# Scheduling of the Strassen right-operand sums and hi/lo splits in the mix phase, through the hand-over to the MLP input phase

A Trainium2 kernel in Tile, reviewed for correctness before it was run.

## The reference

~~~python
import math
import jax, jax.numpy as jnp
from jax import lax
import numpy as np
D_MODEL = 1024
BATCH = 1
SEQ = 2048
DEPTH = 1
D_MIX = D_MODEL
HEAD_DIM = 64
ATT_WIDTH = D_MIX // 2
N_Q_HEADS = ATT_WIDTH // HEAD_DIM
N_KV_HEADS = 2
Q_WIDTH = N_Q_HEADS * HEAD_DIM
KV_WIDTH = N_KV_HEADS * HEAD_DIM
HY_WIDTH = D_MIX - ATT_WIDTH
HY_ORDER = 2
IN_PROJ_WIDTH = Q_WIDTH + 2 * KV_WIDTH + (HY_ORDER + 1) * HY_WIDTH
D_FF = 4 * D_MODEL
GRID_W = 64
Q_BLOCK = 128
ROPE_THETA = 10000.0
SHORT_CONV = 3
FILTER_EMB = 33
FILTER_HIDDEN = 64
N_DIRS = 2
N_FILT = HY_ORDER * N_DIRS * HY_WIDTH
SHORT_DECAY_PCT = 0.3
LONG_DECAY_PCT = 1.5
DECAY_TARGET = 1e-2
EPS = 1e-6
kernel_name = 'hymba_attn_hyena_encoder'
def rms_norm(x, g):
    xf = x.astype(jnp.float32)
    y = xf * lax.rsqrt(jnp.mean(xf * xf, axis=-1, keepdims=True) + EPS)
    return (y * g.astype(jnp.float32)).astype(x.dtype)
def axial_rope_tables(seq_len):
    rows = seq_len // GRID_W
    row = jnp.repeat(jnp.arange(rows, dtype=jnp.float32), GRID_W)
    col = jnp.tile(jnp.arange(GRID_W, dtype=jnp.float32), rows)
    half = HEAD_DIM // 2
    inv_freq = ROPE_THETA ** (-jnp.arange(0, half, 2, dtype=jnp.float32) / half)
    ang_r = row[:, None] * inv_freq[None, :]
    ang_c = col[:, None] * inv_freq[None, :]
    return (jnp.cos(ang_r), jnp.sin(ang_r), jnp.cos(ang_c), jnp.sin(ang_c))
def _rotate(x, cos, sin):
    x1, x2 = jnp.split(x, 2, axis=-1)
    cos = cos[None, :, None, :]
    sin = sin[None, :, None, :]
    return jnp.concatenate([x1 * cos - x2 * sin, x2 * cos + x1 * sin], axis=-1)
def apply_axial_rope(x, cos_r, sin_r, cos_c, sin_c):
    xf = x.astype(jnp.float32)
    half = HEAD_DIM // 2
    out = jnp.concatenate([_rotate(xf[..., :half], cos_r, sin_r),
                           _rotate(xf[..., half:], cos_c, sin_c)], axis=-1)
    return out.astype(x.dtype)
def block_attention(q, k, v):
    b, seq_len = q.shape[0], q.shape[1]
    n_blocks = seq_len // Q_BLOCK
    group = N_Q_HEADS // N_KV_HEADS
    scale = HEAD_DIM ** -0.5
    qb = q.reshape(b, n_blocks, Q_BLOCK, N_KV_HEADS, group, HEAD_DIM).transpose(1, 0, 2, 3, 4, 5)
    def one_block(q_blk):
        s = jnp.einsum('bqkgd,bskd->bkgqs', q_blk, k, preferred_element_type=jnp.float32) * scale
        p = jax.nn.softmax(s, axis=-1).astype(v.dtype)
        return jnp.einsum('bkgqs,bskd->bqkgd', p, v)
    o = lax.map(one_block, qb)
    return o.transpose(1, 0, 2, 3, 4, 5).reshape(b, seq_len, Q_WIDTH)
def short_conv(u, w, bias):
    c = u.shape[-1]
    y = lax.conv_general_dilated(u, w[:, None, :], window_strides=(1,), padding=[(1, 1)],
                                 dimension_numbers=('NWC', 'WIO', 'NWC'), feature_group_count=c)
    return y + bias
def hyena_filters_freq(seq_len, w1, b1, w2, b2, w3, b3, w4, freq, deltas):
    f32 = jnp.float32
    w1, b1, w2, b2, w3, b3, w4, freq, deltas = [a.astype(f32) for a in (w1, b1, w2, b2, w3, b3, w4, freq, deltas)]
    t = jnp.linspace(0.0, 1.0, seq_len, dtype=f32)[:, None]
    bands = (FILTER_EMB - 1) // 2
    w_ang = 2.0 * math.pi * jnp.arange(seq_len, dtype=f32) / seq_len
    band_f = jnp.linspace(1e-4, bands - 1, bands, dtype=f32)
    ang = w_ang[:, None] * band_f[None, :]
    z = jnp.concatenate([t, jnp.cos(ang), -jnp.sin(ang)], axis=-1)
    h = jnp.sin(freq * (z @ w1 + b1))
    h = jnp.sin(freq * (h @ w2 + b2))
    h = jnp.sin(freq * (h @ w3 + b3))
    h = h @ w4
    h = h * jnp.exp(-t * jnp.abs(deltas)[None, :])
    h = h.reshape(seq_len, HY_ORDER, N_DIRS, HY_WIDTH)
    fwd = h[:, :, 0]
    bwd = h[:, :, 1]
    taps = jnp.concatenate([fwd, jnp.zeros((1, HY_ORDER, HY_WIDTH), f32), bwd[:0:-1]], axis=0)
    taps = taps / jnp.sum(jnp.abs(taps), axis=0, keepdims=True)
    return jnp.fft.rfft(taps, axis=0)
def fft_long_conv(z, taps_f):
    seq_len = z.shape[1]
    zf = jnp.fft.rfft(z.astype(jnp.float32), n=2 * seq_len, axis=1)
    return jnp.fft.irfft(zf * taps_f[None], n=2 * seq_len, axis=1)[:, :seq_len]
def hyena_mixer(u, conv_w, conv_b, w1, b1, w2, b2, w3, b3, w4, freq, deltas, skip_d):
    seq_len = u.shape[1]
    uc = short_conv(u, conv_w, conv_b)
    v, x1, x2 = jnp.split(uc, HY_ORDER + 1, axis=-1)
    taps_f = hyena_filters_freq(seq_len, w1, b1, w2, b2, w3, b3, w4, freq, deltas)
    zz = v.astype(jnp.float32)
    gates = (x1, x2)
    for n in range(HY_ORDER):
        conv = fft_long_conv(zz, taps_f[:, n]) + skip_d[n].astype(jnp.float32) * zz
        zz = gates[n].astype(jnp.float32) * conv
    return zz.astype(u.dtype)
def setup_inputs(seed: int = 0) -> dict:
    key = jax.random.key(seed)
    ks = jax.random.split(key, 24)
    f32 = jnp.float32
    def nrm(k, shape, scale):
        return jax.random.normal(k, shape, f32) * scale
    def gain(k, shape):
        return 1.0 + 0.02 * jax.random.normal(k, shape, f32)
    min_decay = math.log(DECAY_TARGET) / LONG_DECAY_PCT
    max_decay = math.log(DECAY_TARGET) / SHORT_DECAY_PCT
    base = jnp.tile(jnp.linspace(min_decay, max_decay, HY_WIDTH, dtype=f32), HY_ORDER * N_DIRS)
    return {
        'x': jax.random.normal(ks[0], (BATCH, SEQ, D_MODEL), f32),
        'norm1_g': gain(ks[1], (DEPTH, D_MODEL)),
        'w_in': nrm(ks[2], (DEPTH, D_MODEL, IN_PROJ_WIDTH), D_MODEL ** -0.5),
        'q_norm_g': gain(ks[3], (DEPTH, HEAD_DIM)),
        'k_norm_g': gain(ks[4], (DEPTH, HEAD_DIM)),
        'hy_conv_w': nrm(ks[5], (DEPTH, SHORT_CONV, (HY_ORDER + 1) * HY_WIDTH), SHORT_CONV ** -0.5),
        'hy_conv_b': nrm(ks[6], (DEPTH, (HY_ORDER + 1) * HY_WIDTH), 0.02),
        'filt_w1': nrm(ks[7], (DEPTH, FILTER_EMB, FILTER_HIDDEN), FILTER_EMB ** -0.5),
        'filt_b1': nrm(ks[8], (DEPTH, FILTER_HIDDEN), 0.02),
        'filt_w2': nrm(ks[9], (DEPTH, FILTER_HIDDEN, FILTER_HIDDEN), FILTER_HIDDEN ** -0.5),
        'filt_b2': nrm(ks[10], (DEPTH, FILTER_HIDDEN), 0.02),
        'filt_w3': nrm(ks[11], (DEPTH, FILTER_HIDDEN, FILTER_HIDDEN), FILTER_HIDDEN ** -0.5),
        'filt_b3': nrm(ks[12], (DEPTH, FILTER_HIDDEN), 0.02),
        'filt_w4': nrm(ks[13], (DEPTH, FILTER_HIDDEN, N_FILT), FILTER_HIDDEN ** -0.5),
        'filt_freq': gain(ks[14], (DEPTH, FILTER_HIDDEN)),
        'filt_deltas': base[None, :] + 0.05 * jax.random.normal(ks[15], (DEPTH, N_FILT), f32),
        'hy_skip_d': nrm(ks[16], (DEPTH, HY_ORDER, HY_WIDTH), 0.1),
        'attn_out_g': gain(ks[17], (DEPTH, ATT_WIDTH)),
        'hy_out_g': gain(ks[18], (DEPTH, HY_WIDTH)),
        'w_out': nrm(ks[19], (DEPTH, D_MIX, D_MODEL), D_MIX ** -0.5),
        'norm2_g': gain(ks[20], (DEPTH, D_MODEL)),
        'w_mlp_in': nrm(ks[21], (DEPTH, D_MODEL, D_FF), D_MODEL ** -0.5),
        'w_mlp_out': nrm(ks[22], (DEPTH, D_FF, D_MODEL), D_FF ** -0.5),
        'final_g': gain(ks[23], (D_MODEL,)),
    }
def reference(x, norm1_g, w_in, q_norm_g, k_norm_g, hy_conv_w, hy_conv_b,
              filt_w1, filt_b1, filt_w2, filt_b2, filt_w3, filt_b3, filt_w4,
              filt_freq, filt_deltas, hy_skip_d, attn_out_g, hy_out_g, w_out,
              norm2_g, w_mlp_in, w_mlp_out, final_g):
    b, seq_len = x.shape[0], x.shape[1]
    cos_r, sin_r, cos_c, sin_c = axial_rope_tables(seq_len)
    h = x
    for i in range(DEPTH):
        a = rms_norm(h, norm1_g[i])
        proj = a @ w_in[i]
        q, k, v, u = jnp.split(proj, [Q_WIDTH, Q_WIDTH + KV_WIDTH, Q_WIDTH + 2 * KV_WIDTH], axis=-1)
        q = rms_norm(q.reshape(b, seq_len, N_Q_HEADS, HEAD_DIM), q_norm_g[i])
        k = rms_norm(k.reshape(b, seq_len, N_KV_HEADS, HEAD_DIM), k_norm_g[i])
        v = v.reshape(b, seq_len, N_KV_HEADS, HEAD_DIM)
        q = apply_axial_rope(q, cos_r, sin_r, cos_c, sin_c)
        k = apply_axial_rope(k, cos_r, sin_r, cos_c, sin_c)
        att = block_attention(q, k, v)
        hy = hyena_mixer(u, hy_conv_w[i], hy_conv_b[i], filt_w1[i], filt_b1[i], filt_w2[i],
                         filt_b2[i], filt_w3[i], filt_b3[i], filt_w4[i], filt_freq[i],
                         filt_deltas[i], hy_skip_d[i])
        mix = jnp.concatenate([rms_norm(att, attn_out_g[i]), rms_norm(hy, hy_out_g[i])], axis=-1)
        h = h + mix @ w_out[i]
        m = rms_norm(h, norm2_g[i])
        h = h + jnp.square(jax.nn.relu(m @ w_mlp_in[i])) @ w_mlp_out[i]
    return rms_norm(h, final_g)
_drawn_inputs = setup_inputs
def setup_inputs(seed=0):
    import zlib
    import numpy as np
    out = dict(_drawn_inputs(seed))
    spreads = {}
    factors = {'q_norm_g': 4.568,
     'k_norm_g': 5.837,
     'filt_b1': 6.413,
     'filt_b2': 4.687,
     'filt_b3': 4.311,
     'filt_freq': 7.416,
     'attn_out_g': 5.562,
     'hy_out_g': 5.521,
     'norm2_g': 3.893,
     'final_g': 2.906}
    for name, (base, spread) in spreads.items():
        noise = np.random.default_rng([zlib.crc32(name.encode()), seed]).standard_normal(out[name].shape)
        drawn = base * np.exp(spread * noise) if base else spread * noise
        out[name] = __import__('jax').numpy.asarray(drawn.astype(out[name].dtype))
    for name, factor in factors.items():
        out[name] = (out[name] * factor).astype(out[name].dtype)
    return out
~~~

## The kernel before

This version read memory that it had not written, or went out of bounds:

~~~text
RuntimeError: Attempt to read data for sbuf tensor ml5_15988 (id: 2370) accessed memory that's potentially conflicting with
  - t2_15281 (line 1284, 
~~~

Parts that the change does not touch are left out, as marked.

~~~python
import math
from contextlib import ExitStack
from itertools import chain, islice
import numpy as np
import concourse.bass as bass
import concourse.tile as tile
from concourse import mybir
from concourse.masks import make_identity
F32 = mybir.dt.float32
F32R = mybir.dt.float32r
I32 = mybir.dt.int32
AF = mybir.ActivationFunctionType
ALU = mybir.AluOpType
AX = mybir.AxisListType
PSUM = bass.MemoryType.PSUM
DRAM = bass.MemoryType.DRAM
P = 128
SEQ = 2048
DM = 1024
NT = SEQ // P
ND = DM // P
HD = 64
NQ = 8
NKV = 2
G = NQ // NKV
QW = NQ * HD
HYW = 512
DFF = 4096
NF = DFF // 256
EPS = 1e-6
RSQRT_BITS = float(0x5F3759DF)
# ... lines 32 to 35 left out
def setup(tc, ctx, a):
# ... lines 37 to 39 left out
    k.cpool = ctx.enter_context(tc.tile_pool(name="cpool", bufs=1))
    k.dram = ctx.enter_context(tc.tile_pool(name="dram", bufs=1, space=DRAM))
    k.ident = k.cpool.tile([P, P], F32, name="ident")
    make_identity(nc, k.ident)
    k.identr = k.cpool.tile([P, P], F32R, name="identr")
    nc.vector.tensor_copy(out=k.identr[:], in_=k.ident[:])
    k.norm = k.cpool.tile([P, 4], F32, name="norm")
    aligned(k.cpool, 64)
    k.q_d = k.dram.tile([NQ, P, SEQ], F32, name="q_d")
    k.k_d = k.dram.tile([NKV, 2, P, SEQ], F32, name="k_d")
    k.v_d = k.dram.tile([NT, P, NKV, HD], F32, name="v_d")
    k.aT_d = k.dram.tile([2, DM, SEQ], F32, name="aT_d")
    k.att_d = k.dram.tile([SEQ, QW], F32, name="att_d")
    k.h_d = k.dram.tile([SEQ, DM], F32, name="h_d")
    k.taps_d = k.dram.tile([2, HYW, 2 * SEQ], F32, name="taps_d")
    k.F_d = k.dram.tile([2, 17, P, 2, HYW], F32, name="F_d")
    k.z_d = k.dram.tile([HYW, SEQ], F32, name="z_d")
    k.zp_d = k.dram.tile([2, HYW, SEQ], F32, name="zp_d")
    k.n2_d = k.dram.tile([HYW], F32, name="n2_d")
    k.uw_d = k.dram.tile([3 * HYW // P, P, 2, ND, P], F32, name="uw_d")
    k.h2_d = k.dram.tile([SEQ, DM], F32, name="h2_d")
    k.mo_d = k.dram.tile([7, P, 4, 512], F32, name="mo_d")
    k.H_d = k.dram.tile([7, NF, 2, P, 512], F32, name="H_d")
    k.u_d = k.dram.tile([3 * HYW, SEQ], F32, name="u_d")
    return k
def aligned(pool, n):
    pool.tile([P, n // 4], F32, name="gap", bufs=1)
def sbuf(k, name, bufs=1, **kw):
    return k.tc.tile_pool(name=name, bufs=bufs, reuse_waits="tile", **kw)
class Banks:
    def __init__(self, k, name, single, double=()):
# ... lines 71 to 73 left out
        self.cm = k.tc.tile_pool(name=name, bufs=1, space=PSUM, reuse_waits="tile")
# ... lines 75 to 79 left out
    def get(self, tag, name, dtype=F32):
        shape = [P, 2, 512] if tag in self.double else [P, 512]
        return self.pool.tile(shape, dtype, name=name, tag=tag, bufs=self.bufs[tag])
def rstd_steps(k, pool, ssq, n, width, name, got):
    nc = k.nc
    y = pool.tile([P, width], F32, name=name + "y")
    r = pool.tile([P, width], F32, name=name, bufs=2)
    e = pool.tile([P, width], F32, name=name + "e")
# ... lines 88 to 94 left out
    nc.vector.scalar_tensor_tensor(out=r[:], in0=e[:], scalar=1.5, in1=r[:], op0=ALU.add, op1=ALU.mult)
    got.append(r)
def rstd_from_root(*args):
    got = []
# ... lines 99 to 125 left out
XL, FL = 1, 3
def qkv_proj(k, pa, ps, side):
    nc, a = k.nc, k.a
    x, w_in = a["x"][0], a["w_in"][0]
    root = pa.tile([P, 1], F32, name="root", bufs=1)
    nc.vector.memset(root[:], 1.0)
    nc.scalar.activation(out=root[:], in_=root[:], func=AF.Sqrt)
    k.g1 = k.cpool.tile([P, ND], F32, name="g1")
    nc.scalar.dma_start(out=k.g1[:], in_=a["norm1_g"][0].rearrange("(d p) -> p d", p=P),
                        allow_slow_non_contiguous=True)
    unit = pa.tile([P, HD], F32, name="unit", bufs=1)
    nc.gpsimd.memset(unit[:], 0.0)
    nc.gpsimd.memset(unit[:, 0:1], 1.0)
    W = QW + 2 * NKV * HD
    wh = pa.tile([P, ND, W], F32R, name="wh", bufs=1)
    wl = pa.tile([P, ND, W], F32R, name="wl", bufs=1)
    def load_w(c0, c1):
        for d in range(ND):
            raw = pa.tile([P, c1 - c0], F32, name=f"wraw{c0}", bufs=2)
# ... lines 145 to 148 left out
    def load_x(t):
        xt = pa.tile([P, DM], F32, name="xt", bufs=2)
        nc.sync.dma_start(out=xt[:], in_=x[t * P:(t + 1) * P, :])
        return xt
    def normed(t, xt):
        xs = pa.tile([P, DM], F32, name="xs", bufs=XL + 1)
        ssq = pa.tile([P, 1], F32, name="ssq")
# ... lines 156 to 159 left out
    def turned(t, xs):
        hi = pa.tile([P, ND, P], F32R, name="ah", bufs=2)
        lo = pa.tile([P, ND, P], F32R, name="al", bufs=2)
# ... lines 163 to 177 left out
    NH = NQ + NKV
    def taken(t, oq, okv):
        y = pa.tile([P, NH, HD], F32, name="y", bufs=2)
        nc.scalar.copy(out=y[:, :NQ], in_=oq[:].rearrange("p (h e) -> p h e", e=HD))
        nc.scalar.copy(out=y[:, NQ:], in_=okv[:, :P].rearrange("p (h e) -> p h e", e=HD))
        v = pa.tile([P, NKV, HD], F32, name="v")
        nc.scalar.copy(out=v[:], in_=okv[:, P:2 * P].rearrange("p (h e) -> p h e", e=HD))
        nc.sync.dma_start(out=k.v_d[t], in_=v[:])
        z = pa.tile([P, NH, HD], F32, name="z", bufs=2)
        nc.scalar.activation(out=z[:, :NQ], in_=oq[:].rearrange("p (h e) -> p h e", e=HD), func=AF.Square)
        nc.scalar.activation(out=z[:, NQ:], in_=okv[:, :P].rearrange("p (h e) -> p h e", e=HD), func=AF.Square)
        cs = pa.tile([P, 2, HD], F32, name="cs", bufs=2)
        nc.sync.dma_start(out=cs[:], in_=a["rope"][t * P:(t + 1) * P])
        for i, s in enumerate((slice(0, NQ), slice(NQ, NH))):
            n = s.stop - s.start
            nc.gpsimd.tensor_mul(out=y[:, s], in0=y[:, s], in1=qkg[:, i:i + 1].to_broadcast([P, n, HD]))
        w = pa.tile([P, NH, HD], F32, name="w", bufs=2)
        nc.gpsimd.tensor_mul(out=w[:], in0=y[:], in1=cs[:, 0:1].to_broadcast([P, NH, HD]))
        return y, z, w, cs
    def norm_rope(t, y, z, w, cs):
        ss = pa.tile([P, NH], F32, name="ss")
# ... lines 199 to 201 left out
        zv = z[:].rearrange("p h (a b e) -> p h a b e", a=2, b=2)
        sv = cs[:, 1].rearrange("p (a b e) -> p a b e", a=2, b=2)
        for ax in range(2):
            for b in range(2):
# ... lines 206 to 209 left out
        hl = pa.tile([P, NH, 2, HD], F32R, name="hl", bufs=FL)
# ... lines 211 to 213 left out
    def twice(hl):
        kk = pa.tile([P, NKV, 2, 2, HD], F32R, name="kk", bufs=FL - 1)
# ... lines 216 to 219 left out
    def finish(t, hl, kk, g):
# ... lines 221 to 224 left out
        qs = pa.tile([P, 4, P], F32R, name="qs", bufs=3)
# ... lines 226 to 237 left out
    qkg = pa.tile([P, 2, HD], F32, name="qkg", bufs=1)
# ... lines 239 to 271 left out
def u_proj(k, pu, ps):
# ... lines 273 to 275 left out
    H, NB = 512, 4
    cw = pu.tile([P, 3, nct], F32, name="cw", bufs=1)
    nc.sync.dma_start(out=cw[:], in_=a["hy_conv_w"][0].rearrange("w (c p) -> p w c", p=P),
                      allow_slow_non_contiguous=True)
    cb = pu.tile([P, nct], F32, name="cb", bufs=1)
    nc.sync.dma_start(out=cb[:], in_=a["hy_conv_b"][0].rearrange("(c p) -> p c", p=P),
                      allow_slow_non_contiguous=True)
    edge = pu.tile([P, nct, 2], F32, name="edge", bufs=1)
    aligned(pu, 64)
    def load_a(b, d):
        t = pu.tile([P, 2, H], F32R, name="aT", bufs=ND)
        nc.sync.dma_start(out=f32(t[:]), in_=k.aT_d[:, d * P:(d + 1) * P, b * H:(b + 1) * H].rearrange("a p t -> p a t"))
        return t
    def load_w(b, ct):
        w = pu.tile([P, 2, ND, P], F32R, name="uw", bufs=2)
# ... lines 291 to 294 left out
        raw = pu.tile([P, ND, P], F32, name="uraw", bufs=2)
# ... lines 296 to 313 left out
    for b in range(NB):
        last = b == NB - 1
        for ct in range(nct):
# ... lines 317 to 320 left out
            u = pu.tile([P, H + 3], F32, name="u", bufs=2)
# ... lines 322 to 342 left out
            y = pu.tile([P, H + 1], F32, name="uy", bufs=2)
# ... lines 344 to 350 left out
def load_k(k, pool, kv, b, bufs):
    c = []
    for part in range(2):
        t = pool.tile([P, 512], F32R, name="kt", bufs=bufs)
        k.nc.sync.dma_start(out=f32(t[:]), in_=k.k_d[kv, part, :, b * 512:(b + 1) * 512])
        c.append(t)
    return c
def load_q(k, n):
    kv, t = n // NT, n % NT
    q = k.early.tile([P, G, P], F32R, name="q", bufs=3)
    q2 = k.early.tile([P, G, P], F32R, name="q2", bufs=3)
# ... lines 362 to 365 left out
def load_v(k, pool, half):
    v = pool.tile([P, NT // 2, NKV, HD], F32, name="vt", bufs=1)
# ... lines 368 to 370 left out
def attention(k, a1, ps, side):
    nc = k.nc
    fold = a1.tile([P, 96], F32, name="fold", bufs=1)[:, :HD + 1]
# ... lines 374 to 376 left out
    one = a1.tile([P, P], F32, name="one", bufs=1)
    nc.vector.memset(one[:], 1.0)
    ones = a1.tile([P, P], F32R, name="ones", bufs=1)
    nc.vector.tensor_copy(out=ones[:], in_=one[:])
    def peak(u, i):
# ... lines 382 to 384 left out
        if i == 0:
            u.top = a1.tile([P, G, 4], F32, name="top", bufs=2)
        nc.vector.tensor_reduce(out=u.top[:, h, b:b + 1], in_=s[:], axis=AX.X, op=ALU.max, negate=True)
        if i == 15:
            low = a1.tile([P, 16], F32, name="low", bufs=2)[:, :G]
            nc.vector.tensor_reduce(out=low, in_=u.top[:], axis=AX.X, op=ALU.min)
            u.diag = a1.tile([P, G, P], F32R, name="diag", bufs=2)
# ... lines 392 to 397 left out
    def weights(u, j):
# ... lines 399 to 403 left out
        p = a1.tile([P, 512], F32, name="p", bufs=PB)
        nc.scalar.activation(out=p[:], in_=s[:], func=AF.Exp)
        if j == 0:
            u.p0 = p
            u.sum = a1.tile([P, 512], F32, name="sum", bufs=2)
        elif j < 15:
            nc.gpsimd.tensor_add(out=u.sum[:], in0=u.p0[:] if j == 1 else u.sum[:], in1=p[:])
        else:
            u.os = [a1.tile([P, 512], F32, name="os", bufs=OSB) for i in range(2)]
# ... lines 413 to 416 left out
    def weighted(u, j, p):
# ... lines 418 to 421 left out
        if j == 15:
            for i in range(2):
                nc.scalar.copy(out=u.os[i][:HD], in_=u.o[i * HD:(i + 1) * HD])
            u.both = a1.tile([P, 512], F32, name="ob", bufs=1)
            nc.gpsimd.tensor_add(out=u.both[:], in0=u.os[0][:], in1=u.os[1][:])
    def finish(u):
# ... lines 428 to 431 left out
        r = a1.tile([P, 16], F32, name="r", bufs=2)[:, :G]
        nc.vector.reciprocal(out=r, in_=fv[:, :, HD])
        ao = a1.tile([P, G, HD], F32, name="ao", bufs=2)
# ... lines 435 to 437 left out
    def begin(n):
# ... lines 439 to 443 left out
        if n == 0:
            vt.append(load_v(k, a1, 1))
        if 0 < n < NT and n % 3 == 0 and n // 3 <= 3:
            kt[1, n // 3 - 1] = load_k(k, a1, 1, n // 3 - 1, 10)
# ... lines 448 to 456 left out
    for step in range(-AHEAD, total + FIN + 1):
        if 0 <= step < total:
            hold.append(weights(units[step // 16], step % 16))
        if step == 16 * NT - 12:
            kt[1, 3] = load_k(k, k.early, 1, 3, 4)
        i = step + AHEAD
        if i < total:
            if i % 16 == 0:
                units.append(begin(i // 16))
            peak(units[i // 16], i % 16)
        if i >= SH + 16 and (i - SH) % 16 == 0 and i - SH <= total:
# ... lines 468 to 483 left out
LAG, RUN = 2, 8
AHEAD = 22
SH = 2
PB = 14
RATE = 1.0
MA, MB = 1, 6
START = 0
FIN = 3
OSB = 2
UW_VEC = 0, 1, 2, 3, 4, 5, 6, 7
NOP = 8
NRAW = 4
def mix_weights(k, pool, part):
    nc, a = k.nc, k.a
    wo, raws = [], []
    for c in range(4):
        r0 = (4 * part + c) * P
        raw = pool.tile([P, DM], F32, name="oraw", tag="raw", bufs=NRAW)
        (nc.scalar if part else nc.sync).dma_start(out=raw[:], in_=a["w_out"][0, r0:r0 + P, :])
        raws.append(raw)
    yield
    for c, raw in enumerate(raws):
        g = k.go[:, 4 * part + c:4 * part + c + 1]
        hi, lo = (k.wa.tile([P, DM], F32R, name="wo", tag="op", bufs=NOP) for _ in range(2))
        nc.scalar.mul(out=hi[:], in_=raw[:], mul=g)
        nc.vector.scalar_tensor_tensor(out=lo[:], in0=raw[:], scalar=g, in1=f32(hi[:]),
                                       op0=ALU.mult, op1=ALU.subtract)
        wo.append((hi, lo))
        yield wo
def mix_setup(k, pool):
    nc, a = k.nc, k.a
    k.go = k.wa.tile([P, 8], F32, name="go")
# ... lines 516 to 520 left out
    k.hssq = k.wa.tile([P, NT], F32, name="hssq")
# ... lines 522 to 524 left out
def operand_parts(k, src):
    hi = k.wa.tile([P, 4, P], F32R, name="oh", bufs=2)
    lo = k.wa.tile([P, 4, P], F32R, name="ol", bufs=2)
# ... lines 528 to 530 left out
def att_operands(k, ps, t, got):
    nc = k.nc
    ax = k.wa.tile([P, QW], F32, name="mx", bufs=2)
# ... lines 534 to 536 left out
    sq = k.wa.tile([P, 4, P], F32, name="sq")
    ssq = k.wa.tile([P, 16], F32, name="assq", bufs=2)[:, :1]
    nc.scalar.activation(out=sq[:].rearrange("p c t -> p (c t)"), in_=ax[:], func=AF.Square, accum_out=ssq)
    tp = ps.get("s", "at")
    for c in range(4):
        nc.tensor.transpose(tp[:, c * P:(c + 1) * P], ax[:, c * P:(c + 1) * P], k.ident[:])
    yield
    got.extend(operand_parts(k, tp[:].rearrange("p (c t) -> p c t", t=P)))
    yield from rstd_steps(k, k.wa, ssq, QW, 1, "ar", got)
def hy_load(k, n, t):
    first = n < 2
    parts = []
    for i in range(2):
        name = "mx" if n % 3 == 2 else ("oh", "ol")[i]
        p = k.wa.tile([P, 4, P], F32R, name=name, bufs=2)
        src = k.zp_d[i, :, t * P:(t + 1) * P].rearrange("(c p) t -> p c t", p=P)
        for c in range(4 if first else 1):
            cs = slice(c, c + 1) if first else slice(0, 4)
            k.nc.sync.dma_start(out=f32(p[:, cs]), in_=src[:, cs])
        parts.append(p)
    return parts
def project(k, ps, j, h, wo, hi, lo, r):
    d = ps.get("s", "op")
    js = slice(j * 512, (j + 1) * 512)
    for c in range(4):
        mm3(k, d[:], hi[:, c], lo[:, c], wo[c][0][:, js], wo[c][1][:, js], c == 0, c == 3)
        yield
    k.nc.vector.scalar_tensor_tensor(out=h, in0=d[:], scalar=r[:], in1=h, op0=ALU.mult, op1=ALU.add)
def att_part(k, pool, ps, ts):
    nc, x = k.nc, k.a["x"][0]
    ops = []
    yield from att_operands(k, ps, ts[0], ops)
    for i, t in enumerate(ts):
        nxt = []
        steps = att_operands(k, ps, ts[i + 1], nxt) if i + 1 < len(ts) else iter(())
        for j in range(2):
            at = slice(t * P, (t + 1) * P), slice(j * 512, (j + 1) * 512)
            h = pool.tile([P, 512], F32, name="h", bufs=HB)
            nc.sync.dma_start(out=h[:], in_=x[at])
            for _ in project(k, ps, j, h[:], k.wo0, *ops):
                pump(steps)
                yield
            nc.sync.dma_start(out=k.h_d[at], in_=h[:])
        ops = nxt
CYCLE = (5, 1), (1, 0), (2, 0), (3, 1), (6, 0), (4, 1), (7, 0)
USES = 1, 2, 6, 7, 5, 3, 4
def products(n):
    return [(i - back, p) for i in range(n + 1) for p, back in CYCLE if 0 <= i - back < n]
def left_sums(engine, s1, s2, s3, s4, a11, a12, a21, a22):
    engine.tensor_add(out=s1, in0=a21, in1=a22)
    engine.tensor_sub(out=s2, in0=s1, in1=a11)
    engine.tensor_sub(out=s3, in0=a11, in1=a21)
    engine.tensor_sub(out=s4, in0=a12, in1=s2)
def right_sums(engine, t1, t2, t3, b11, b12, b22):
    engine.tensor_sub(out=t1, in0=b12, in1=b11)
    engine.tensor_sub(out=t2, in0=b22, in1=t1)
    engine.tensor_sub(out=t3, in0=b22, in1=b12)
M_SLOT = {1: 0, 2: 1, 3: 3, 4: 6, 5: 4, 6: 5, 7: 2}
def mix(k, mo, pool, ps, wo, mlp):
    nc, a = k.nc, k.a
    g2 = pool.tile([P, ND], F32, name="g2", bufs=1)
    nc.scalar.dma_start(out=g2[:], in_=a["norm2_g"][0].rearrange("(d p) -> p d", p=P), allow_slow_non_contiguous=True)
    k.mh, k.ml = ([mo.tile([P, 4, 512], F32R, name=f"m{part}{i}", bufs=1) for i in range(7)] for part in "hl")
    order = [(half, i, s) for half in range(2) for i in range(4) for s in range(2)]
    tiles = [8 * half + 4 * s + i for half, i, s in order]
    hr, = k.hr
    def load(n):
        u = Ctx()
        u.n, u.t, u.order = n, tiles[n], order[n]
        u.h = pool.tile([P, DM], F32, name="h", bufs=3)
        nc.sync.dma_start(out=u.h[:], in_=k.h_d[u.t * P:(u.t + 1) * P, :])
        u.parts = hy_load(k, n, u.t)
        u.d = None
        return u
    def products(u, j, cs):
        if u.d is None:
            u.d = [ps.get("s", "op") for _ in range(2)]
        js = slice(j * 512, (j + 1) * 512)
        for c in cs:
            mm3(k, u.d[j][:], u.parts[0][:, c], u.parts[1][:, c], wo[c][0][:, js], wo[c][1][:, js], c == 0, c == 3)
    def added(u, j):
        js = slice(j * 512, (j + 1) * 512)
        nc.vector.scalar_tensor_tensor(out=u.h[:, js], in0=u.d[j][:], scalar=hr[:, u.t:u.t + 1], in1=u.h[:, js],
                                       op0=ALU.mult, op1=ALU.add)
    def squared(u):
        nc.scalar.activation(out=u.m[:], in_=u.h[:], func=AF.Square, scale=DM ** -0.5, accum_out=u.ssq[:])
    def room(u):
        u.m = mo.tile([P, DM], F32, name="m", tag="raw", bufs=NRAW)
        u.ssq = pool.tile([P, 1], F32, name="r2s", bufs=2)
    def normed(u):
        nc.sync.dma_start(out=k.h2_d[u.t * P:(u.t + 1) * P, :], in_=u.h[:])
        y, r, e = (pool.tile([P, 1], F32, name=f"r2{x}", bufs=2) for x in "yre")
        nc.vector.tensor_scalar(out=y[:], in0=u.ssq[:], scalar1=EPS, scalar2=None, op0=ALU.add)
        nc.scalar.activation(out=e[:], in_=y[:], func=AF.Sqrt)
        nc.vector.reciprocal(out=r[:], in_=e[:])
        nc.vector.tensor_mul(out=e[:], in0=r[:], in1=r[:])
        nc.vector.scalar_tensor_tensor(out=e[:], in0=e[:], scalar=-0.5, in1=y[:], op0=ALU.mult, op1=ALU.mult)
        nc.vector.scalar_tensor_tensor(out=r[:], in0=e[:], scalar=1.5, in1=r[:], op0=ALU.add, op1=ALU.mult)
        nc.vector.tensor_scalar_mul(out=u.m[:, :512], in0=u.h[:, :512], scalar1=r[:])
        nc.scalar.mul(out=u.m[:, 512:], in_=u.h[:, 512:], mul=r[:])
    def turned(u):
        u.tp = ps.get("x", "mt")
        for c in range(2):
            for d in range(4):
                nc.tensor.transpose(u.tp[:, c, d * P:(d + 1) * P], u.m[:, (4 * c + d) * P:(4 * c + d + 1) * P],
                                    k.ident[:])
    def taken(u):
        half, i, s = u.order
        cs = slice(i * P, (i + 1) * P)
        if s == 0:
            k.sa = pool.tile([P, 2, 4, P], F32, name="sa", bufs=2)
        else:
            k.sb = pool.tile([P, 5, 4, P], F32, name="sb", bufs=1)
        b = k.sb if s else k.sa
        for c in range(2):
            for d in range(4):
                nc.scalar.mul(out=b[:, c, d], in_=u.tp[:, c, d * P:(d + 1) * P], mul=g2[:, 4 * c + d:4 * c + d + 1])
        if s:
            op = [k.sa[:, 0], k.sa[:, 1]] + [k.sb[:, j] for j in range(5)]
            b11, b21, b12, b22, t1, t2, t4 = op
            engine = nc.gpsimd if half and i == 3 else nc.vector
            def keep(*js):
                for j in js:
                    dst = k.mo_d[j, :, :, cs] if half else f32(k.ml[j][:, :, cs])
                    nc.sync.dma_start(out=dst, in_=op[j])
            def sub(out, in0, in1, *js):
                engine.tensor_sub(out=out, in0=in0, in1=in1)
                keep(*js)
            keep(0, 1)
            sums.append(lambda: sub(t1, b12, b11, 4))
            sums.append(lambda: sub(t2, b22, t1, 5, 3))
            sums.append(lambda: sub(b12, b22, b12, 2))
            sums.append(lambda: sub(t4, b21, t2, 6))
            if not half:
                splits.extend((j, cs) for j in (0, 1, 5, 3, 4, 2, 6))
    def add_up(n):
        for _ in range(min(n, len(sums))):
            sums.pop(0)()
    def split(n):
        for _ in range(min(n, len(splits))):
            j, cs = splits.pop(0)
            hi, lo = k.mh[j][:, :, cs], k.ml[j][:, :, cs]
            nc.scalar.copy(out=hi, in_=f32(lo))
            nc.vector.tensor_sub(out=lo, in0=f32(lo), in1=f32(hi))
    sums, splits = [], []
    queue = [load(0), load(1)]
    old = older = None
    for n in range(NT):
        u = queue.pop(0)
        if n + 2 < NT:
            queue.append(load(n + 2))
        if n == NT - 2:
            next(mlp)
        if n == 0:
            v = queue[0]
            for w in (u, v):
                for j in range(2):
                    products(w, j, (0, 1, 2))
            for j in range(2):
                products(u, j, (3,))
        elif n == 1:
            for j in range(2):
                products(u, j, (3,))
        elif n < NT - 1:
            for j in range(2):
                products(u, j, range(4))
        else:
            for c in range(4):
                for j in range(2):
                    products(u, j, (c,))
        if old:
            added(old, 1)
            squared(old)
            add_up(2)
            normed(old)
            if older:
                taken(older)
            turned(old)
        room(u)
        if n < NT - 1:
            added(u, 0)
            split(3)
        older, old = old, u
    split(99)
    next(mlp)
    for j in range(2):
        added(old, j)
    squared(old)
    add_up(99)
    normed(old)
    taken(older)
    turned(old)
    taken(old)
    add_up(99)
LEAD = 5
def mlp_in(k, mo, ps):
    nc, a = k.nc, k.a
    NB = 2 * DFF // 256
    raws, sums, ops, blk = {}, {}, {}, {}
    k.mi = None
    def load(n):
        raws[n] = []
        for i in range(2):
            raw = mo.tile([P, ND, P], F32, name="w1raw", tag="raw", bufs=NRAW)
            f0 = n % (NB // 2) * 256 + i * P
            nc.sync.dma_start(out=raw[:], in_=a["w_mlp_in"][0, :, f0:f0 + P].rearrange("(d p) f -> p d f", p=P))
            raws[n].append(raw)
    def prepare(n, p):
        if p == 6 and n == 0:
            load(1)
        if p == 1:
            q = {f"{r + 1}{c + 1}": raws[n][r][:, 4 * c:4 * c + 4] for r in range(2) for c in range(2)}
            sums[n] = {1: q["11"], 2: q["12"], 4: q["22"], 0: q}
        if p == 6:
            t = [k.mi.tile([P, 4, P], F32, name=f"ws{i}", bufs=1 + (i == 3))[:] for i in range(4)]
            q = sums[n][0]
            left_sums(nc.gpsimd if n else nc.vector, *t, q["11"], q["12"], q["21"], q["22"])
            sums[n].update({3: t[3], 5: t[0], 6: t[1], 7: t[2]})
        op = k.wa.tile([P, 2, 4, P], F32R, name="wop", tag="op", bufs=NOP)
        nc.scalar.copy(out=op[:, 0], in_=sums[n][p])
        nc.vector.tensor_sub(out=op[:, 1], in0=sums[n][p], in1=f32(op[:, 0]))
        ops[n, p] = op
        if p == 4 and n + 2 < NB:
            load(n + 2)
    def right(p):
        j = M_SLOT[p]
        nc.sync.dma_start(out=f32(k.ml[j][:]), in_=k.mo_d[j])
        nc.scalar.copy(out=k.mh[j][:], in_=f32(k.ml[j][:]))
        nc.vector.tensor_sub(out=k.ml[j][:], in0=f32(k.ml[j][:]), in1=f32(k.mh[j][:]))
    def tile(name, bufs):
        return k.mi.tile([P, 512], F32, name=name, bufs=bufs)
    def extra(name, tag, bufs):
        return k.wa.tile([P, 512], F32, name=name, tag=tag, bufs=bufs)
    def add(x, u, name="r", bufs=4, t=None):
        t = t or tile(name, bufs)
        nc.vector.tensor_add(out=t[:], in0=x, in1=u[:])
        return t
    def keep(n, p, t):
        half, f = n // (NB // 2), n % (NB // 2)
        nc.sync.dma_start(out=k.H_d[p - 1, f, half], in_=t[:])
    def square(t, vector):
        if vector:
            nc.vector.scalar_tensor_tensor(out=t[:], in0=t[:], scalar=0.0, in1=t[:], op0=ALU.max, op1=ALU.mult)
        else:
            nc.scalar.activation(out=t[:], in_=t[:], func=AF.Relu)
            nc.gpsimd.tensor_mul(out=t[:], in0=t[:], in1=t[:])
    def bank(p):
        return ps.get("x", "g")[:, 0] if p in (7, 3) else ps.get("s", "g")[:]
    def product(n, p):
        op, j, g = ops.pop((n, p)), M_SLOT[p], bank(p)
        for c in range(4):
            mm3(k, g, op[:, 0, c], op[:, 1, c], k.mh[j][:, c], k.ml[j][:, c], c == 0, c == 3)
        return g
    load(0)
    yield
    seq = products(NB)
    early = []
    for x in seq[:2]:
        prepare(*x)
        early.append(product(*x))
    yield
    for x in seq[2:LEAD]:
        prepare(*x)
    for i, (n, p) in enumerate(seq):
        if i + LEAD < len(seq):
            prepare(*seq[i + LEAD])
        if p == 1:
            blk[n] = Ctx()
        b, g = blk[n], early[i] if i < 2 else product(n, p)
        if n == NB // 2 - 1:
            right(p)
        if p == 1:
            b.p1 = tile("sn", 2)
            nc.scalar.copy(out=b.p1[:], in_=g)
        elif p == 2:
            b.a11 = add(g, b.p1, t=extra("a11", "mx", 2))
            square(b.a11, True)
            keep(n, 1, b.a11)
        elif p == 6:
            b.u2 = add(g, b.p1, "u2", 1)
        elif p == 7:
            b.g7 = g
            b.v = add(g, b.u2)
        elif p == 5:
            b.u4 = add(g, b.u2, "u4", 1)
            b.a22 = add(b.g7, b.u4)
            square(b.a22, True)
            keep(n, 4, b.a22)
        elif p == 3:
            b.a21 = add(g, b.u4)
            square(b.a21, False)
            b.s1, b.s2 = extra("s1", "oh", 2), extra("s2", "ol", 2)
            nc.gpsimd.tensor_add(out=b.s1[:], in0=b.a21[:], in1=b.a22[:])
            keep(n, 5, b.s1)
            nc.gpsimd.tensor_sub(out=b.s2[:], in0=b.s1[:], in1=b.a11[:])
            keep(n, 6, b.s2)
            nc.gpsimd.tensor_sub(out=b.a21[:], in0=b.a11[:], in1=b.a21[:])
            keep(n, 7, b.a21)
        elif p == 4:
            nc.vector.tensor_add(out=b.v[:], in0=g, in1=b.v[:])
            square(b.v, False)
            keep(n, 2, b.v)
            s4 = extra("s4", "sq", 1)
            nc.gpsimd.tensor_sub(out=s4[:], in0=b.v[:], in1=b.s2[:])
            keep(n, 3, s4)
OUT_ORDER = 1, 6, 7, 4, 2, 5, 3
def mlp_out(k, pool, ps):
    nc, a = k.nc, k.a
    steps = [(p, f) for p in OUT_ORDER for f in range(NF)]
    w_out = a["w_mlp_out"][0].rearrange("(f r p) n -> r f p n", r=2, p=P)
    hs, u = {}, {}
    for t in range(8):
        hs[0, t] = pool.tile([P, DM], F32, name="hs0", bufs=8)
    k.gf = pool.tile([P, DM], F32, name="gf", bufs=1)
    held = {"o": [pool.tile([P, DM], F32, name="o", bufs=4)], "wr": [], "ah": [], "x": [], "bh": [], "ar": []}
    def get(name, shape, bufs, dtype=F32):
        if held[name]:
            return held[name].pop()
        return pool.tile(shape, dtype, name=name, bufs=bufs)
# ... lines 856 to 867 left out
    for t in range(8):
        hs[1, t] = pool.tile([P, DM], F32, name="hs1", bufs=8)
# ... lines 870 to 898 left out
    def prepare(i):
# ... lines 900 to 927 left out
        if p == 5:
            x, = last[f]
            last[f] = [pool.tile([P, 512], F32R, name="x", bufs=2 * NF)[:] for part in range(2)]
# ... lines 931 to 952 left out
    def final(s, t):
        h = hs[s, t]
        o = get("o", [P, DM], 4)
        ssq = pool.tile([P, 1], F32, name="fs", bufs=2)
# ... lines 957 to 989 left out
OLOAD, OPREP = 3, 2
WRB = 4
MAGIC = 1.5 * 2.0 ** 23
TWO_PI = (6.28125, 0.0019353071795864769)
PI_IN = 3.1415925
def sin_argument(k, pool, ps, bias, freq):
    nc = k.nc
    x = pool.tile([P, 512], F32, name="sx", bufs=6)
    n = pool.tile([P, 512], F32, name="sn", bufs=2)
# ... lines 999 to 1006 left out
FH = 64
def filter_hidden(k, f1, ps):
    nc, a = k.nc, k.a
    H = FH
    w1 = f1.tile([66, P], F32, name="w1")
    w2 = f1.tile([P, P], F32, name="w2")
    w3 = f1.tile([P, 2, P], F32, name="w3")
    fb = f1.tile([P, 3], F32, name="fb")
    fr = f1.tile([P, 1], F32, name="fr")
# ... lines 1016 to 1036 left out
    for b in range(4):
        z = f1.tile([66, 512], F32, name="z", bufs=2)
        nc.sync.dma_start(out=z[:], in_=a["zT"][:, b * 512:(b + 1) * 512])
        args.append(argument(w1[:], z[:], fb[:, 0:1]))
        yield
    hid = sines(args)
    args = []
    for b in range(4):
        args.append(argument(w2[:], hid[b][:], fb[:, 1:2]))
        yield
    hid = sines(args)
    for b0 in range(0, 4, 2):
        args = []
        for b in (b0, b0 + 1):
            for i in range(2):
                args.append(argument(w3[:, i], hid[b][:], fb[:, 2:3]))
                yield
        for n, h3 in enumerate(sines(args)):
# ... lines 1055 to 1058 left out
def filter_taps(k, f1, ps):
    nc, a = k.nc, k.a
    w4h = f1.tile([P, 4, HYW], F32R, name="w4h")
    w4l = f1.tile([P, 4, HYW], F32R, name="w4l")
    for c in range(4):
        w4 = f1.tile([P, HYW], F32, name="w4", tag="taps", bufs=3)
# ... lines 1065 to 1068 left out
    dl = f1.tile([P, 16], F32, name="dl")
    nc.sync.dma_start(out=dl[:], in_=a["filt_deltas"][0].rearrange("(c p) -> p c", p=P),
                      allow_slow_non_contiguous=True)
    dn = f1.tile([P, 16], F32, name="dn")
    nc.vector.tensor_scalar_mul(out=dn[:], in0=dl[:], scalar1=-1.0)
    nc.vector.tensor_tensor(out=dn[:], in0=dn[:], in1=dl[:], op=ALU.min)
    ab = f1.tile([P, 2, 4, 8], F32, name="ab")
    first = f1.tile([P, 2, 4], F32, name="first")
    skip = f1.tile([P, 2, 4], F32, name="skip")
    nc.sync.dma_start(out=skip[:], in_=a["hy_skip_d"][0].rearrange("o (c p) -> p o c", p=P),
                      allow_slow_non_contiguous=True)
    for b in range(4):
        s = slice(b * 512, (b + 1) * 512)
        for i in range(2):
            tr = f1.tile([P, 512], F32, name="tr", bufs=2)
            nc.sync.dma_start(out=tr[:], in_=a["trow"][i:i + 1, s].to_broadcast([P, 512]))
            for o in range(2):
                for ct in range(4):
                    ci = o * 8 + i * 4 + ct
                    cs = slice(ct * P, (ct + 1) * P)
                    ex = f1.tile([P, 512], F32, name="ex", bufs=2)
                    nc.scalar.activation(out=ex[:], in_=tr[:], func=AF.Exp, scale=dn[:, ci:ci + 1])
                    d = ps.get("u", "ft")
                    for part, w in enumerate((w4h, w4l)):
                        nc.tensor.matmul(d[:], w[:, o * 2 + i, cs], k.hc[:, i, s], start=part == 0, stop=part == 1)
                    tp = f1.tile([P, 512], F32, name="taps", bufs=3)
                    nc.vector.tensor_mul(out=tp[:], in0=d[:], in1=ex[:])
                    if i == 1 and b == 0:
                        nc.vector.memset(tp[:, 0:1], 0.0)
                    if i == 0 and b == 0:
                        nc.vector.tensor_copy(out=first[:, o, ct:ct + 1], in_=tp[:, 0:1])
                    nc.sync.dma_start(out=k.taps_d[o, cs, i * SEQ + b * 512:i * SEQ + (b + 1) * 512], in_=tp[:])
                    nc.scalar.activation(out=ex[:], in_=tp[:], func=AF.Abs,
                                         accum_out=ab[:, o, ct, 4 * i + b:4 * i + b + 1])
                    yield
    total = f1.tile([P, 2, 4], F32, name="total")
# ... lines 1105 to 1114 left out
TB = 3
FEED_F, FEED_C, HB = (6, 5), (3, 4), 3
HF = P // 2
EDGES = 0, 16
class Tables:
# ... lines 1120 to 1125 left out
    def ahead(self):
# ... lines 1127 to 1129 left out
        if k1 in EDGES:
            t = self.pool.tile([P, 2, P], F32, name=f"te{half}", bufs=2)
            nc.sync.dma_start(out=t[:], in_=self.k.a["dft_edges"][half, k1 // 16])
        else:
            t = self.pool.tile([P, 1, P], F32, name=f"tw{half}", bufs=TB)
# ... lines 1135 to 1138 left out
class Feed:
    def __init__(self, k, name, table, src, engines, bufs, wait=0):
# ... lines 1141 to 1144 left out
        self.table = self.mem.tile([P, table.shape[1]], F32, name="table")
# ... lines 1146 to 1151 left out
    def fill(self, fold=True):
        more = True
        while more:
            more = False
            if self.loaded < self.limit and self.loaded - self.folded < self.xb:
                view, gb = self.src[self.loaded]
                x = self.mem.tile([P, 4, P], F32, name="x", bufs=self.xb)
                self.k.nc.sync.dma_start(out=x[:], in_=view[:, 4 * gb:4 * gb + 4])
                self.x.append(x)
                self.loaded += 1
                more = True
            if fold and self.x and self.folded - self.used < self.eb - 1:
                self.e.append(self.fold(self.x.pop(0)))
                self.folded += 1
                more = True
    def fold(self, x):
        engine = self.engines[self.folded % len(self.engines)](self.k.nc)
        e = self.mem.tile([P, 4, P], F32, name="e", bufs=self.eb)
# ... lines 1170 to 1190 left out
def fwd_dft(k, ps, tables, Af, j):
    res = []
    for i, k1 in enumerate(EDGES if j == 0 else (j,)):
        t = tables.ready.pop(k1)
        d = ps.get("x", "X")
        for ri in range(2):
            m, at = (ri, i ^ ri) if j == 0 else (0, ri)
            k.nc.tensor.matmul(d[:, ri], t[:, m], Af[:, 2 * j + at], start=True, stop=True)
        res.append((k1, d))
    return res
def taps_ahead(k, ps):
# ... lines 1202 to 1204 left out
def filter_dft(k, g1, ps, side):
    nc, a = k.nc, k.a
    A = g1.tile([P, P, P], F32, name="A")[:]
    Af = by_freq(A)
    rot = g1.tile([P, 17, 3], F32, name="rot")
    nc.scalar.dma_start(out=rot[:], in_=a["dft_shift"])
    for o in range(2):
# ... lines 1212 to 1228 left out
        for j in range(16):
            tables.ahead()
            for k1, d in fwd_dft(k, ps, tables, Af, j):
                f = g1.tile([P, 2, HYW], F32, name="F", bufs=3)
# ... lines 1233 to 1242 left out
FOLD = gps, vec, gps, gps
PUMP_F = 6, 2
FB = 6
FOLD_C = 8
PUMP_C = 4, 1, 3, 1
def hy_sums(k, cz):
    nc = k.nc
    n2 = cz.tile([P, HYW // 8], F32, name="n2")
# ... lines 1251 to 1254 left out
    mask = cz.tile([P, NT], F32, name="mask")
    nc.vector.tensor_reduce(out=mask[:], in_=k.ident[:].rearrange("p (c j) -> p j c", j=NT), axis=AX.X, op=ALU.add)
    sel = cz.tile([P, HYW // 8, NT], F32, name="sel")
# ... lines 1258 to 1261 left out
def conv(k, o, c1, ps, side):
# ... lines 1263 to 1267 left out
    A = c1.tile([P, P, P], F32, name="A")[:]
    Af = by_freq(A)
    for gb in range(16):
# ... lines 1271 to 1273 left out
        for b in range(2):
            s = ps.get("s", "cs")
            for g in range(2):
                nc.tensor.matmul(s[:, g * 256:(g + 1) * 256], e[:, 2 * b + g], k.feed.table[:], start=True, stop=True)
            unload(k, A, s, 2 * gb + b)
    k.feed.fill()
    def product(k1, d):
        F = c1.tile([P, 2, HYW], F32, name="F", bufs=FB)
        y = F[:]
        nc.sync.dma_start(out=y, in_=k.F_d[o, k1])
        t2 = c1.tile([P, 2, HYW], F32, name="t2", bufs=2)
# ... lines 1285 to 1309 left out
    for j in range(16):
# ... lines 1311 to 1313 left out
        got = [product(*x) for x in fwd_dft(k, ps, fwd, Af, j)]
        hold.append((j, [product_sums(*x) for x in got]))
        if len(hold) > 2:
            inverse(*hold.pop(0))
# ... lines 1318 to 1322 left out
    def turned(gb):
        b = c1.tile([P, 2, 512], F32, name="b", bufs=2)
# ... lines 1325 to 1330 left out
    d4 = c1.tile([P, 2, 2, P], F32, name="d4")
# ... lines 1332 to 1339 left out
    def parts(gb, z, z2, hl):
        nc.scalar.activation(out=z2, in_=z, func=AF.Square)
        squares.append((gb, z2))
        nc.vector.tensor_sub(out=hl[:, 1], in0=z, in1=f32(hl[:, 0]))
        for i in range(2):
# ... lines 1345 to 1350 left out
    for gb in range(16):
# ... lines 1352 to 1356 left out
        both = c1.tile([P, 2, HYW], F32, name="both", tag="F", bufs=FB)
# ... lines 1358 to 1366 left out
        odd = c1.tile([P, 2, HYW], F32, name="odd", tag="t2", bufs=2)[:, 0, :4 * HF].rearrange("p (g m) -> p g m", m=HF)
# ... lines 1368 to 1376 left out
        hl = cz.tile([P, 2, 4, P], F32R, name="zp", bufs=3)
# ... lines 1378 to 1409 left out
def dft_tables():
# ... lines 1411 to 1436 left out
    for f in range(17):
        cs, sn = np.cos(at * ang[f]), np.sin(at * ang[f])
        if f in EDGES:
            i = f // 16
            edges[0, i, :HF, 0], edges[0, i, HF:, 1] = cs, (-sn if i else sn)
            edges[1, i, :, 0, :HF], edges[1, i, :, 1, HF:] = cs.T, sn.T
        else:
            turns[0, f - 1] = np.concatenate([cs, sn])
            turns[1, f - 1] = turns[0, f - 1].T
    shift = np.stack([np.cos(63.5 * ang), np.sin(63.5 * ang), -np.sin(63.5 * ang)], -1).transpose(1, 0, 2)
# ... lines 1447 to 1449 left out
def rope_table():
    row = np.repeat(np.arange(SEQ // 64, dtype=np.float32), 64)
    col = np.tile(np.arange(64, dtype=np.float32), SEQ // 64)
# ... lines 1453 to 1468 left out
INPUTS = ["x", "norm1_g", "w_in", "q_norm_g", "k_norm_g", "hy_conv_w", "hy_conv_b", "filt_w1", "filt_b1",
          "filt_w2", "filt_b2", "filt_w3", "filt_b3", "filt_w4", "filt_freq", "filt_deltas", "hy_skip_d",
          "attn_out_g", "hy_out_g", "w_out", "norm2_g", "w_mlp_in", "w_mlp_out", "final_g"]
def encoder_layer(tc, a):
    with ExitStack() as ctx:
        k = setup(tc, ctx, a)
        with sbuf(k, "hid") as hid, sbuf(k, "early") as k.early:
            k.hc = hid.tile([P, 2, SEQ], F32R, name="hc")
# ... lines 1477 to 1502 left out
def kernel(**inputs):
# ... lines 1504 to 1509 left out
    for name, v in given.items():
        arrays[f"in_{name}"] = v
        a[name] = nc.dram_tensor(f"in_{name}", v.shape, mybir.dt.from_np(v.dtype), kind="ExternalInput").ap()
    a["out"] = nc.dram_tensor("out", (1, SEQ, DM), F32, kind="ExternalOutput").ap()
# ... lines 1514 to 1518 left out
~~~

## The change

The mix phase forms seven right-hand operands for a Strassen-Winograd product. It spreads their subtractions over later tiles through a `sums` queue and their float32r hi/lo splits through a `splits` queue. The change makes the registration of the splits a fifth entry of `sums`, behind the four subtractions of the same column block, so that a block is split only after all seven operands have been sent to `k.ml`. `add_up(3)` keeps the five entries inside two tile trips, and an `add_up(99)` ahead of `split(99)` drains the queue before the first MLP products.

~~~diff
--- before.py
+++ after.py
@@ -667,9 +667,9 @@
             sums.append(lambda: sub(t2, b22, t1, 5, 3))
             sums.append(lambda: sub(b12, b22, b12, 2))
             sums.append(lambda: sub(t4, b21, t2, 6))
             if not half:
-                splits.extend((j, cs) for j in (0, 1, 5, 3, 4, 2, 6))
+                sums.append(lambda: splits.extend((j, cs) for j in (0, 1, 5, 3, 4, 2, 6)))
     def add_up(n):
         for _ in range(min(n, len(sums))):
             sums.pop(0)()
     def split(n):
@@ -706,9 +706,9 @@
                     products(u, j, (c,))
         if old:
             added(old, 1)
             squared(old)
-            add_up(2)
+            add_up(3)
             normed(old)
             if older:
                 taken(older)
             turned(old)
@@ -716,8 +716,9 @@
         if n < NT - 1:
             added(u, 0)
             split(3)
         older, old = old, u
+    add_up(99)
     split(99)
     next(mlp)
     for j in range(2):
         added(old, j)
~~~

## The check

The check is the build for the chip, then a run in the instruction-level simulator with its race detector on. The run must end, and the outputs must be finite and agree with the reference within bounds. The ways it can end:

A. it passes
B. a data race: two accesses to the same memory (SBUF, PSUM or DRAM) that nothing orders, a PSUM bank conflict among them
C. a semaphore race: a wait that different increments can meet, or an increment or clear that is not ordered with a wait and can change what the wait sees
D. deadlock or hang: instructions wait on each other for ever, whether the build finds the cycle, the simulator stops, or the run times out
E. NaN or inf turns up in an output or on the way
F. wrong values: finite, but they differ from the reference by more than the check allows
G. a read of memory that was never written or still holds another tile's data, or an access out of bounds
H. the build refuses the kernel: no space, an operand or instruction that the hardware rules do not allow, or a check of the builder such as low-precision accumulation
I. the chip stops the program with an error

## The review, before the run

The earlier failure fits the old order. At n=3, `taken` queued the splits at once, and `split(3)` in the same trip popped j=0, 1, 5. Only `keep(0, 1)` had been issued, so `ml5` was read before any DMA wrote it. Later trips of `mix` and the MLP phases probably never ran in that version, so they need tracing too.

**Queue counts.** `taken(older)` at trip n handles tile n-2.
- First half: `taken` of tiles 1, 3, 5, 7 runs at n=3, 5, 7, 9 and pushes five entries each. `add_up(3)` runs three in the next trip and two in the one after, before that trip's `taken`. The queue is therefore empty at every push.
- Splits are registered at n=5, 7, 9 and 11, seven each. With `split(3)` per trip, the backlog after n=5..14 is 4, 1, 5, 2, 6, 3, 7, 4, 1, 0. All 28 are done at n=14, so `split(99)` is only a safeguard.
- Second half: four entries per pair, drained 3 then 1. Tile 13, pushed at n=15, is drained by the new `add_up(99)`. Tile 15 is drained by the last one.

**`k.ml` and `k.mh`.** When a block's `(j, cs)` entries are registered, `keep(0, 1)` and the keeps for 4, 5 and 3, 2, 6 have all been issued for the same `cs`. Each split reads exactly those columns. `next(mlp)` after the loop reads slots 0 and 1 over all 512 columns, after every split. Tile sees the DMA, ACT copy, DVE subtraction and matmul in that order.

**Closures.** `cs`, `half`, `engine`, `op` and the seven views are locals of one `taken` call. The new lambda binds that call's `cs`, so a later tile cannot redirect it.

**`sb`, one slot.** The next `sb` is first written in `taken` at n=5, 7, and so on. The previous tile's last subtraction and keep come from `add_up` earlier in the same trip. The in-place `sub(b12, b22, b12, 2)` follows the read of `b12` for `t1`.

**`sa`, two slots.** Tile 0's `sa` is last read by the `t4` sum at n=5. The third `sa` is written at n=6. Safe.

**`raw`, four slots.** `load(0)` at n=14 takes two. `m` for tiles 13, 14 and 15 rotates through the others, each released after `turned`. `load(1)` comes only in `prepare(0, 6)`, after mix has finished. No cycle.

**PSUM.** `taken(older)` reads the transposes before `turned(old)` writes new ones. The accumulator allocation order is untouched, and the two early MLP products come as before.

**DRAM.** `k.mo_d` is written by second-half keeps, all emitted before `right(p)` reads it. `right(p)` follows `product(15, p)` on the same operand slot, so the first token half is finished with it.

**Algebra.** `t4 = b21 - t2` has the opposite sign to the usual form, and p=4 adds it: `nc.vector.tensor_add(out=b.v[:], in0=g, in1=b.v[:])`. The map `M_SLOT` matches the operand list, with 7 on slot 2 (`b22-b12`) and 3 on slot 3. The U2, U4 and C22 chain is correct, and `u2`, `u4`, `a11`, `s2` and `ws3` each live within their buffer counts.

**Build.** No allocation, shape or dtype changes. Subtractions move earlier and splits later, and the reads behind each slot reuse still precede it in code order.

The least trusted place is the code after n=3 that the earlier run probably did not reach, above all `mlp_out`, much of which is not shown. The change does not touch it.

A 83%, B 2%, C 1%, D 3%, E 1%, F 4%, G 4%, H 1%, I 1%

Forecast: A

## The result

The version passed the check. It also gave the right result on a Trainium2 chip.

## Why

The result decides for the new order, and the earlier run shows what the old one did wrong. Its message names `ml5` as the tensor read and `t2`, a `conv` tile, as a tile whose memory the read potentially conflicts with; the printed message is cut off there.

In the old code the whole split list was queued inside `taken`. `taken` of tile 1 runs at n=3 and issues only `keep(0, 1)`. `split(3)` in the same trip pops j=0, 1, 5 from `(0, 1, 5, 3, 4, 2, 6)`. The third pop reads `k.ml[5]`, whose first DMA write comes from `sub(t2, b22, t1, 5, 3)`, run by `add_up` one trip later. The read therefore met memory that the tool still counted as the `conv` tile's.

**The order now.** The line `sums.append(lambda: splits.extend(...))` is the fifth entry of a block, behind the four subtractions. `sums` is emptied from the front. When the fifth entry runs, the keeps for 4, then 5 and 3, then 2, then 6 have been emitted, and 0 and 1 before them. The splits read the same `cs` columns that those DMAs write. Tile orders a read after writes that precede it in code, so the code order settles it.

**The counts.** First-half pushes come at n=3, 5, 7, 9, with five entries each. `add_up(3)` runs three in the next trip and two in the one after, before that trip's `taken`. The queue is empty at each push. With seven splits registered at n=5, 7, 9, 11 and three popped per trip, the last of 28 pops falls at n=14. Both early MLP products come after the loop and read slots 0 and 1 complete.

**The single `sb` slot.** `k.sb` has `bufs=1`, and the next one is first written in the `taken` two trips later. That holds because the previous block's last subtraction is emitted before it, by `add_up` in the same trip. The change from 2 to 3 matters here. With five entries and `add_up(2)`, the registration of block 1 would be left over at n=5. Block 3's `t4` subtraction would then wait until n=8, while the new `sb` is written at n=7. A reader of the old tile would stand after the write that reuses its slot. This slip was not run, and how the tool would report it is not settled.

**Closures.** `cs`, `half`, `op` and `engine` are locals of one `taken` call, so a delayed lambda keeps its own block. Had `cs` been a variable shared across calls, the delayed entry would have named the wrong columns. That too was not run.

**The new `add_up(99)`.** By the counts, the only entries left after the loop are the four of tile 13. They are second-half ones that send to `k.mo_d` and register no splits. The call is therefore not needed for the first-half splits; it moves tile 13's sums earlier. `right(p)` reads `k.mo_d` only in the later MLP phase, after the last `add_up(99)` as well.

What the evidence does not settle: there is no run with only the lambda, or only the `3`, so the share of each edit in the pass rests on the counts. Parts of `mlp_out` are left out above; that they hold is known from the passing run alone.

## On a chip

A simulator pass alone leaves open what depends on the state of the chip: the Trainium skill's PSUM page says that PSUM data and written bits persist between kernels in a process, and that a mistaken accumulation flag gives wrong numbers without an error. For this version the chip run reported above came out right. What the old read of `ml5` would have returned on a chip is not run.

## The review in hindsight

The forecast of a pass was right. The deciding step was placing the old failure exactly: "`split(3)` in the same trip popped j=0, 1, 5. Only `keep(0, 1)` had been issued", which matches the `ml5` named in the tool message. From there the review counted the new queue trip by trip: five entries drained as three and two, the queue empty at every push, and the split backlog at zero by n=14. These numbers hold when counted again against `order`, `add_up` and `split`.

It also checked what a delayed queue can break elsewhere: the one-slot `sb`, the two-slot `sa`, and the locals bound by the lambda. Its point that the previous block's last subtraction comes "earlier in the same trip" is what keeps `sb` safe.

The place it trusted least, `mlp_out`, held. There is no real flaw in the chain that led to the forecast.

## What to carry to other kernels

When work is put off through a queue, a consumer's entry belongs behind the last producer's entry in the same queue; registering it beside the first producer lets it overtake the rest. When a queue gains an entry per block, count the drain per trip again, and check that no entry that reads a one-slot buffer is still queued when the next block writes that buffer. When a tool message names a tile that was read too early, match it to the exact read, since that points to the cause and gives a read to check against the new order.
